# A change to a kernel

A Trainium2 kernel in Tile. Each change is traced through the code before it is run; then its result is given, and at the end why.

## The inputs

From the reference program:

~~~python
D_MODEL = 1024
BATCH = 1
SEQ = 256
DEPTH = 2
CTX_LEN = 256
GRID_W = 64
EPS = 1e-6
A_WIDTH = D_MODEL // 4
A_HEADS = 4
A_HEAD_DIM = A_WIDTH // A_HEADS
CHUNK = 128
B_WIDTH = D_MODEL // 2
B_HEADS = 4
B_V_DIM = B_WIDTH // B_HEADS
B_QK_DIM = B_V_DIM // 2
ROPE_AXIS_DIM = B_QK_DIM // 2
ROPE_THETA = 10000.0
Q_BLOCK = 128
C_WIDTH = D_MODEL // 4
C_CONV = 31
MIX_WIDTH = A_WIDTH + B_WIDTH + C_WIDTH
QK_COLS = B_HEADS * 2 * B_QK_DIM
COL_A = 0
COL_Q = COL_A + 2 * A_WIDTH
COL_K = COL_Q + QK_COLS
COL_V = COL_K + QK_COLS
COL_C = COL_V + B_WIDTH
IN_COLS = COL_C + 2 * C_WIDTH
D_FF = ((8 * D_MODEL // 3 + 127) // 128) * 128
FFN_CONV = 3
F32 = jnp.float32
CHUNK_2 = 64
HEAD_DIM = 64
ROT_DIM = HEAD_DIM // 4
ROPE_THETA_2 = 500000.0
N_HEADS_A = 6
N_HEADS_B = 5
N_HEADS_C = 5
WIDTH_A = N_HEADS_A * HEAD_DIM
WIDTH_B = N_HEADS_B * HEAD_DIM
WIDTH_C = N_HEADS_C * HEAD_DIM
MIX_WIDTH_2 = WIDTH_A + WIDTH_B + WIDTH_C
IDX_HEADS = 8
IDX_DIM = 64
TOPK_MAX = 256
def setup_inputs(seed=0):
    out = dict(first_inputs(seed))
    for name, value in second_inputs(seed + 1).items():
        if name != "x":
            out[name + "_2"] = value
    return out
def setup_inputs(seed=0):
    import zlib
    import numpy as np
    out = dict(_drawn_inputs(seed))
    spreads = {}
    factors = {'ln_v_g': 3.315,
     'ln_v_b': 7.24,
     'b_s': 7.297,
     'q_norm_g': 5.54,
     'k_norm_g': 5.204,
     'conv_b': 8.0,
     'ln_c_g': 4.159,
     'ln_c_b': 8.0,
     'ffn_conv_b': 4.86,
     'ada_b_2': 5.612,
     'norm1_g_2': 5.146,
     'rel_bias_2': 4.992,
     'norm2_g_2': 3.903}
    for name, (base, spread) in spreads.items():
        noise = np.random.default_rng([zlib.crc32(name.encode()), seed]).standard_normal(out[name].shape)
        drawn = base * np.exp(spread * noise) if base else spread * noise
        out[name] = __import__('jax').numpy.asarray(drawn.astype(out[name].dtype))
    for name, factor in factors.items():
        out[name] = (out[name] * factor).astype(out[name].dtype)
    return out
~~~

## The kernel

This version passes the check below. Parts that the changes do not touch are left out, as marked.

~~~python
import math
from contextlib import ExitStack, contextmanager
import numpy as np
import concourse.bass as bass
import concourse.tile as tile
from concourse import mybir
F32 = mybir.dt.float32
F32R = mybir.dt.float32r
I32 = mybir.dt.int32
AF = mybir.ActivationFunctionType
ALU = mybir.AluOpType
AX = mybir.AxisListType
PSUM = bass.MemoryType.PSUM
D = 1024
NC = 8
DFF = 2816
EPS = 1e-6
NEG = -1e30
GELU_C = math.sqrt(2.0 / math.pi)
GROUPS = ((0, 8), (8, 8), (16, 6))
TMQ_W = (256, 256, 80, 256, 256, 256)
TMV_W = (256, 256, 256, 256)
# ... lines 23 to 35 left out
CM1_N = _o
CP2 = {}
_o = 0
for _n, _w in (("b_mod", 48), ("n1", 8), ("n2", 8), ("bfm", 34)):
    CP2[_n] = (_o, _o + _w)
    _o += _w
CP2_N = _o
C0_N = 128 + 128 + 128 + 8
C1_N = 512 + 384
INV1 = np.asarray([1065353216, 1058010522, 1050798235, 1043732615, 1036831949, 1030116803, 1023510242, 1016180025,
                   1008981770, 1001931932, 995049015, 988353832, 981668463, 974350870, 967166815, 960132947],
                  np.uint32).view(np.float32)
INV2 = np.asarray([0x3F800000, 0x3E4693AF, 0x3D1A08C8, 0x3BEEF74E, 0x3AB95D22, 0x398FC8F8, 0x385F10C4, 0x372D07A7],
                  np.uint32).view(np.float32)
LATE_CONV = 600
ORDER = {0: "q0 k0 v0 q1 s k1 s v1 s c0 s c1 t s a0 s a1 f s g f f f s f f n f f f f".split(),
         1: "q0 k0 v0 q1 s k1 s v1 c0 s c1 t a0 a1 s g n".split()}
FILL_MIX, FILL_OUT, FILL_DOWN = 0, {("a", 0): 2, ("a", 1): 2, ("b", 0): 2, ("b", 1): 2}, 2
FILL_PAIR0 = (0, 1, 1, 1, 1, 0, 0, 0, 0, 0, 0)
DOTS = {("a", 0): [(("a", 1), f) for f in range(48)],
        ("a", 1): [(("b", 0), f) for f in range(12, 44)],
        ("b", 0): [(("b", 1), f) for f in range(4, 44)]}
WI = "q0 k0 v0 q1 k1 v1 c0 c1 a0 a1".split()
DOT_PAIR = {("a", 0): 5, ("a", 1): 4, ("b", 0): 4}
class Kern:
    def __init__(self, nc, tc, A, out, dbg=None):
        self.nc, self.tc, self.A, self.out = nc, tc, A, out
        self.dbg = dbg or {}
        self.uid = 0
    def nm(self, s):
        self.uid += 1
        return f"{s}_{self.uid}"
    def T(self, pool, shape, tag, dt=F32, bufs=None):
        kw = {} if bufs is None else {"bufs": bufs}
        return pool.tile(shape, dt, tag=tag, name=self.nm(tag), **kw)
    def P(self, tag):
        return self.ps[tag].tile([128, 512], F32, tag=tag, name=self.nm("ps" + tag))
    def probe(self, name, ap):
        if name in self.dbg:
            self.nc.sync.dma_start(self.dbg[name], ap)
    def act(self, out, in_, func, **kw):
        self.nc.scalar.activation(out, in_, func, **kw)
    def ts(self, out, in0, s1, s2=None, op0=ALU.mult, op1=None):
        if s2 is None:
            self.nc.vector.tensor_scalar(out, in0, s1, None, op0=op0)
        else:
            self.nc.vector.tensor_scalar(out, in0, s1, s2, op0=op0, op1=op1)
    def tt(self, out, a, b, op):
        self.nc.vector.tensor_tensor(out, a, b, op=op)
    def stt(self, out, in0, s, in1, op0, op1):
        self.nc.vector.scalar_tensor_tensor(out, in0, s, in1, op0=op0, op1=op1)
    def mm(self, out, lhsT, rhs, start, stop):
        self.nc.tensor.matmul(out, lhsT, rhs, start=start, stop=stop)
    def tr(self, out, in_):
        self.nc.tensor.transpose(out, in_, self.ident[:])
    @contextmanager
    def late(self, by):
        p = self.tc.cur_priority
        self.tc.cur_priority = p + by
        yield
        self.tc.cur_priority = p + (self.tc.cur_priority - p - by)
    def rsqrt(self, x, n, pool=False):
        y = self.T(self.small, [128, n], f"rs_y{n}")
        a = self.T(self.small, [128, n], f"rs_a{n}")
        t = self.T(self.small, [128, n], f"rs_t{n}")
        self.ts(y[:].bitcast(I32), x.bitcast(I32), -0.5, float(0x5F3759DF), ALU.mult, ALU.add)
        if pool:
            g = self.nc.gpsimd
            g.tensor_scalar(t[:], x, -0.5, None, op0=ALU.mult)
            for _ in range(3):
                g.tensor_tensor(a[:], y[:], y[:], op=ALU.mult)
                g.tensor_tensor(a[:], a[:], t[:], op=ALU.mult)
                g.tensor_scalar(a[:], a[:], 1.5, None, op0=ALU.add)
                g.tensor_tensor(y[:], y[:], a[:], op=ALU.mult)
            return y
        self.ts(t[:], x, -0.5)
        for _ in range(3):
            self.tt(a[:], y[:], y[:], ALU.mult)
            self.tt(a[:], a[:], t[:], ALU.mult)
            self.stt(y[:], a[:], 1.5, y[:], ALU.add, ALU.mult)
        return y
    def load_units(self, n):
        while self.loaded < min(n, self.wend):
            src, kc, w, kind = self.wlist[self.loaded]
            pieces, o = [], 0
            shapes = [(kc, 128)] * (w // 128) if kind == "c" else [(4, w)] * (kc // 4)
            for nk, nw in shapes:
                raw = self.T(self.rawp, [128, nk, nw], "raw")
# ... lines 124 to 126 left out
                if kind not in ("c", "k"):
                    pieces.append(raw)
                    continue
                hi = self.T(self.hlp, [128, nk, nw], "whi", F32R)
                lo = self.T(self.hlp, [128, nk, nw], "wlo", F32R)
                hv, lv = hi[:].rearrange("p k w -> p (k w)"), lo[:].rearrange("p k w -> p (k w)")
                self.act(hv, rv, AF.Copy)
                self.tt(lv, rv, hv.bitcast(F32), ALU.subtract)
                pieces.append((hi, lo))
            self.units.append((pieces, kc))
            self.loaded += 1
    def unit(self, mod=False):
        i = self.used
        assert (self.wlist[i][3] not in ("c", "k")) == mod, (i, self.wlist[i][3])
        self.load_units(i + 1 + self.ahead)
        self.used += 1
        u = self.units[i]
        self.units[i] = None
        return u
    def mm_fm(self, ps, unit, c0, rhs, kcs=None, parts=None, order=None, first=True, last=True):
        pieces, kc = unit
        hi, lo = pieces[c0 // 128]
        lst = []
        for k in range(kc):
            if kcs is not None and k not in kcs:
                continue
            rows = slice(0, 128) if parts is None or k not in parts else parts[k]
            lst.append((hi[rows, k, :], lo[rows, k, :], *rhs(k, rows)))
        if order is not None:
            lst = [lst[i] for i in order]
        n = len(lst)
        for i, (wh, wl, rh, rl) in enumerate(lst):
            self.mm(ps, wh, rh, first and i == 0, False)
            self.mm(ps, wh, rl, False, False)
            self.mm(ps, wl, rh, False, last and i == n - 1)
    def mm_tm(self, ps, unit, lhs):
        pieces, kc = unit
        for k in range(kc):
            hi, lo = pieces[k // 4]
            hh, hl = lhs(k)
            self.mm(ps, hh, hi[:, k % 4, :], k == 0, False)
            self.mm(ps, hl, hi[:, k % 4, :], False, False)
            self.mm(ps, hh, lo[:, k % 4, :], False, k == kc - 1)
    def mod_calc(self, key, u, halves, tag="md"):
        _, stat, modT, cp = self.mods[key]
        ps = self.P(tag)
# ... lines 173 to 183 left out
        self.tt(m, m, cp[0][:, b0:b0 + 2].unsqueeze(2).to_broadcast([128, 2, 2]), ALU.add)
    def dots(self, n):
        dotq, cond, pool = self.dot_of
        for _ in range(min(n, len(dotq))):
            key, f = dotq.pop(0)
            _, _, modT, cp = self.mods[key]
            w = self.T(pool, [128, D], "dw", bufs=2)
            self.nc.sync.dma_start(w[:], self.A["wmt"][2 * (key[0] == "b") + key[1] - 1, f])
            ss = (0, 1) if key[0] == "a" and f < 16 else (0,)
            for s in ss:
                j = w if s == ss[-1] else self.T(pool, [128, D], "dw", bufs=2)
                self.nc.vector.tensor_tensor_reduce(j[:], w[:], cond[2 if key[0] == "b" else s][:], 1.0, 0.0, ALU.mult,
                                                    ALU.add, accum_out=modT[:, f, s:s + 1])
            b = cp[0][:, cp[1] + f:cp[1] + f + 1]
            self.ts(modT[:, f, 0:len(ss)], modT[:, f, 0:len(ss)], b, op0=ALU.add)
    def fill(self, n):
        for _ in range(n):
            if self.used < len(self.wlist) and self.wlist[self.used][3] not in ("c", "k"):
                key, u = self.wlist[self.used][3]
                self.mod_calc(key, u, self.unit(mod=True)[0])
    def sq_add(self, s, c):
        x = self.x[s][:, c, :]
        if c == 0:
            self.acc[s] = self.T(self.tmp, [128, 256], "acc", bufs=2)
            self.act(self.acc[s][:], x, AF.Square)
        else:
            sq = self.T(self.tmp, [128, 256], "t1")
            self.act(sq[:], x, AF.Square)
            self.tt(self.acc[s][:], self.acc[s][:], sq[:], ALU.add)
    def norm_rb(self, s):
        acc = self.acc[s]
        ps = self.P("tp")
        for b in range(2):
            self.mm(ps[:, b:b + 1], acc[:, 128 * b:128 * b + 128], self.ones[:, 0:1], True, True)
        t = self.T(self.small, [128, 2], "nst")
        self.ts(t[:], ps[:, 0:2], 1.0 / D, EPS, ALU.mult, ALU.add)
        r = self.rsqrt(t[:], 2)
        dg = self.T(self.tmp, [128, 2, 128], "t1")
        for b in range(2):
            self.ts(dg[:, b, :], self.ident[:], r[:, b:b + 1])
        pb = self.P("tp")
        self.mm(pb[:, 0:256], self.ones[:], dg[:].rearrange("p b t -> p (b t)"), True, True)
        return pb
    def norm(self, streams, key, gcol, sh, sc, h, step=8):
        modT = self.mods[key][2]
        cp = self.mods[key][3][0]
        pbs = [self.rb.pop(s, None) or self.norm_rb(s) for s in streams]
        a = {s: self.T(self.small, [128, 8], "nA") for s in streams}
        for c in range(NC):
            for i, s in enumerate(streams):
                if c % step == 0:
                    self.stt(a[s][:, c:c + step], modT[:, 8 * sc + c:8 * sc + c + step, s], 1.0,
                             cp[:, gcol + c:gcol + c + step], ALU.add, ALU.mult)
                u = self.T(self.tmp, [128, 256], "t1")
                hi = h[:, c, 0, 256 * i:256 * i + 256]
                lo = h[:, c, 1, 256 * i:256 * i + 256]
                shc = modT[:, 8 * sh + c, s:s + 1]
                self.stt(u[:], self.x[s][:, c, :], a[s][:, c:c + 1], pbs[i][:, 0:256], ALU.mult, ALU.mult)
                self.act(hi, u[:], AF.Identity, bias=shc)
                self.stt(lo, u[:], shc, hi.bitcast(F32), ALU.add, ALU.subtract)
    def resid(self, ps, streams, key, g, m):
        modT = self.mods[key][2]
        for i, s in enumerate(streams):
            x = self.x[s][:, m, :]
            self.stt(x, ps[:, 256 * i:256 * i + 256], modT[:, 8 * g + m, s:s + 1], x, ALU.mult, ALU.add)
    def split(self, hi, lo, src, scale):
        self.act(hi, src, AF.Copy, scale=scale)
        self.stt(lo, src, scale, hi.bitcast(F32), ALU.mult, ALU.subtract)
    def layer1(self, l):
        nc, tc = self.nc, self.tc
        key = ("a", l)
        last = l == 1
        streams = (0,) if last else (0, 1)
        T = 256 * len(streams)
        lam_init = 0.8 - 0.6 * math.exp(-0.3 * l)
        cp = self.cp[key]
        W = lambda n: slice(*CP1[n])
        M = lambda n: slice(*CM1[n])
        h = self.T(self.hp, [128, 8, 2, 512], "h", F32R)
        self.norm((0, 1), key, CP1["n1"][0], 0, 1, h, step=2 if l == 0 else 8)
        if l == 0:
            self.probe("h0", h[:].bitcast(F32))
        with ExitStack() as es:
            mp = es.enter_context(tc.tile_pool(name=f"mix{l}", bufs=1))
            t2 = es.enter_context(tc.tile_pool(name=f"mixt{l}", bufs=1))
            w2 = lambda n=512: self.T(t2, [128, n], "w2", bufs=self.nw2)
            wE = lambda: self.T(t2, [128, 512], "wE", bufs=self.nwE)
            mixA = self.T(mp, [128, 2, 2, T], "mixA", F32R)
            mixB, mixC = {}, []
            cm = self.T(mp, [128, 256], "cm")
            nc.scalar.dma_start(cm[:], self.A["cm1"][l, :, 0:256])
            cma = self.T(mp, [128, CM1_N - 512], "cma")
            nc.scalar.dma_start(cma[:], self.A["cm1"][l, :, 512:CM1_N])
            MA = lambda n: slice(CM1[n][0] - 512, CM1[n][1] - 512)
            lam = self.T(self.small, [128, 4], "lam")
            lt = w2()
# ... lines 280 to 283 left out
            self.act(lam[:, 2:4], lam[:, 0:2], AF.Exp)
            self.tt(lam[:, 0:1], lam[:, 2:3], lam[:, 3:4], ALU.subtract)
            self.ts(lam[:, 1:2], lam[:, 0:1], lam_init, -1.0, ALU.add, ALU.mult)
            gl = self.T(self.small, [128, 1], "gl")
# ... lines 288 to 308 left out
            def conv_in(c):
                u = self.unit()
                pa, pg = self.P("mm"), self.P("mm")
                self.mm_fm(pa[:, 0:T], u, 0, fm)
                self.mm_fm(pg[:, 0:T], u, 128, fm)
                th = w2()
                self.act(th[:, 0:T], pg[:, 0:T], AF.Tanh, scale=0.5)
                self.stt(cbuf[:, c, :, 15:271], th[:, 0:T].rearrange("p (s t) -> p s t", s=nS), 1.0,
                         pa[:, 0:T].rearrange("p (s t) -> p s t", s=nS), ALU.add, ALU.mult)
# ... lines 318 to 320 left out
            def qk(w, u0, npair, dst):
                u = self.unit()
                for pr in range(npair):
# ... lines 324 to 335 left out
                    self.tt(qn[:].rearrange("p (g d) -> p g d", d=64), qs[:].rearrange("p (g d) -> p g d", d=64),
                            r[:].unsqueeze(2).to_broadcast([128, 8, 64]), ALU.mult)
                    qr, sc = qn, qkg[:, 0:1] if w == "q" else qkg[:, 1:2]
                    if pr == 0:
                        qr, sc = w2(), -0.125 if w == "q" else 1.0
                        q4 = qn[:].rearrange("p (b g d) -> p b g d", b=2, d=64)
                        m2 = sq
# ... lines 343 to 358 left out
            def vproj(u0):
                if not Vt:
                    Vt.append(self.T(mp, [128, 4, 512], "V"))
                V = Vt[0]
                u = self.unit()
                for pr in range(2):
                    ps = self.P("mm")
                    for b in range(2):
                        self.mm_tm(ps[:, 256 * b:256 * b + 256], u, tmb(2 * pr + b))
                    self.act(V[:, 2 * pr:2 * pr + 2, 256 * u0:256 * u0 + 256],
                             ps[:].rearrange("p (b d) -> p b d", b=2), AF.Copy)
            def attn(u0, qb):
# ... lines 371 to 375 left out
                V = Vt[0]
                for i in range(2):
                    hd = 2 * u0 + i
                    E = []
# ... lines 380 to 420 left out
            def gelu2(dst, ps):
                t = w2()
                th = w2()
                n = dst.shape[-1]
                self.act(t[:, 0:n], ps, AF.Square, scale=math.sqrt(0.044715))
                self.stt(t[:, 0:n], t[:, 0:n], 1.0, ps, ALU.add, ALU.mult)
                self.act(th[:, 0:n], t[:, 0:n], AF.Tanh, scale=GELU_C)
                self.stt(dst, th[:, 0:n], 1.0, ps, ALU.add, ALU.mult)
# ... lines 429 to 449 left out
            def gm_u():
                u2 = gm["u"] = self.T(mp, [128, 2, T], "u2")
                u = self.unit()
                for c in range(2):
                    ps = self.P("mm")
                    self.mm_fm(ps[:, 0:T], u, 128 * c, fm)
                    gelu2(u2[:, c, :], ps[:, 0:T])
            wsv = cma[:, MA("ws")].rearrange("p (h t) -> p h t", h=4)
            bsv = cma[:, MA("bs")].rearrange("p (c t) -> p c t", c=2)
            def gate():
# ... lines 460 to 467 left out
                for c in range(2):
# ... lines 469 to 478 left out
                    self.stt(gb[:, 0:T], gb[:, 0:T], 0.5, u2[:, c, :], ALU.mult, ALU.mult)
                    self.split(mixA[:, c, 0, :], mixA[:, c, 1, :], gb[:, 0:T], 1.0)
            cyb = []
            def conv_taps():
                cy = self.T(mp, [128, 2, T], "cy")
                cyb.append(cy)
                for k in range(31):
                    for c in range(2):
                        yv = cy[:, c, :].rearrange("p (s t) -> p s t", s=nS)
                        iv = cbuf[:, c, :, k:k + 256]
                        if k == 0:
                            bias = cp[:, CP1["cb"][0] + c:CP1["cb"][0] + c + 1]
                            self.ts(yv, iv, cw[:, c, 0:1], bias, ALU.mult, ALU.add)
                        else:
                            self.stt(yv, iv, cw[:, c, k:k + 1], yv, ALU.mult, ALU.add)
            def conv_norm():
# ... lines 495 to 497 left out
                for pr in range(nS):
# ... lines 499 to 511 left out
                    for b in range(2):
                        self.ts(cn[:, 2 * pr + b, :], ps[:, 256 * b:256 * b + 256], mv[:, b, 0:1], r[:, b:b + 1],
                                ALU.subtract, ALU.mult)
                for c in range(2):
                    ps = self.P("tp")
# ... lines 517 to 522 left out
                    self.stt(z[:, 0:T], th[:, 0:T], 1.0, z[:, 0:T], ALU.add, ALU.mult)
                    self.split(mixC[0][:, c, 0, :], mixC[0][:, c, 1, :], z[:, 0:T], 0.5)
            todo = [(u0, qb) for u0 in range(2) for qb in range(2 * nS)]
            before = []
            def step():
                cur = attn(*todo.pop(0))
                if before:
                    attn_fin(*before.pop())
                before.append(cur)
            for w in ORDER[l]:
                if w[0] in "qk":
                    qk(w[0], int(w[1]), nS if w[0] == "q" else 2, qT if w[0] == "q" else kT)
                elif w[0] == "v":
                    vproj(int(w[1]))
                elif w[0] == "c":
                    conv_in(int(w[1]))
                elif w == "t":
                    with self.late(LATE_CONV):
                        conv_taps()
                elif w == "f":
                    self.fill(1)
                else:
                    {"s": step, "a0": gm_v, "a1": gm_u, "g": gate, "n": conv_norm}[w]()
            attn_fin(*before.pop())
            assert not todo
            if l == 0:
                self.probe("qT", qT[:])
                self.probe("kT", kT[:])
                self.probe("V", Vt[0][:])
            mk = {0: (mixA, 0), 1: (mixA, 1), 2: (mixB[0], 0), 3: (mixB[0], 1), 4: (mixB[1], 0), 5: (mixB[1], 1),
                  6: (mixC[0], 0), 7: (mixC[0], 1)}
            mx = lambda k, rows: tuple(mk[k][0][rows, mk[k][1], j, :] for j in range(2))
            for q in range(4):
                u = self.unit()
                for i in range(2):
                    m = 2 * q + i
                    ps = self.P("mm")
                    self.mm_fm(ps[:, 0:T], u, 128 * i, mx, order=(0, 1, 6, 7, 2, 3, 4, 5))
                    self.resid(ps, streams, key, 2, m)
                    for s in streams:
                        self.sq_add(s, m)
        self.fill(FILL_OUT[key])
        if l == 0:
            self.probe("xmid", self.x[0][:])
            self.probe("xcmid", self.x[1][:])
        self.ffn(key, streams, CP1["n2"][0], conv=True)
    def ffn(self, key, streams, gcol, conv):
        nc, tc = self.nc, self.tc
        nS = len(streams)
        T = 256 * nS
        cp = self.cp[key]
        h = self.T(self.hp, [128, 8, 2, T], "h", F32R)
        self.norm(streams, key, gcol, 3, 4, h)
        fm = lambda k, rows: (h[rows, k, 0, :], h[rows, k, 1, :])
        with ExitStack() as es:
            fp = es.enter_context(tc.tile_pool(name=self.nm("ffn"), bufs=1))
            w2 = lambda: self.T(fp, [128, T], "w2", bufs=self.nf2)
            hids = {}
            dotq = list(DOTS.get(key, ()))
            cond = {}
            self.dot_of = (dotq, cond, fp)
            def dot_prep():
                for i in sorted({2 if k[0] == "b" else i for k, _ in dotq for i in range(2)}):
                    cr = self.T(fp, [128, D], "dw", bufs=2)
                    ct = cond[i] = self.T(fp, [128, D], f"ct{i}")
                    nc.scalar.dma_start(cr[:], self.A["crep"][:, i, :])
                    self.act(ct[:], cr[:], AF.Tanh, scale=0.5)
                    self.stt(ct[:], ct[:], 1.0, cr[:], ALU.add, ALU.mult)
                    self.act(ct[:], ct[:], AF.Copy, scale=0.5)
            def pairs(g):
                c0, n = GROUPS[g]
                if nS == 2:
                    hid, p0 = self.T(fp, [128, n, 2, T], "hid", F32R, bufs=2), 0
                else:
                    hid, p0 = hids[0] if hids else self.T(fp, [128, 22, 2, T], "hid", F32R), c0
                hids[g] = hid
                for p in range(n // 2):
                    ug = self.unit()
                    pg = []
                    for i in range(2):
                        ps = self.P("mm")
                        self.mm_fm(ps[:, 0:T], ug, 128 * i, fm)
                        c = c0 + 2 * p + i
                        y, th = w2(), w2()
                        if conv:
                            o, b = CP1["fw"][0] + 3 * c, CP1["fb"][0] + c
                            self.act(y[:], ps[:, 0:T], AF.Identity, scale=cp[:, o + 1:o + 2], bias=cp[:, b:b + 1])
                            yv = y[:].rearrange("p (s t) -> p s t", s=nS)
                            pv = ps[:, 0:T].rearrange("p (s t) -> p s t", s=nS)
                            self.stt(yv[:, :, 1:256], pv[:, :, 0:255], cp[:, o:o + 1], yv[:, :, 1:256], ALU.mult, ALU.add)
                            self.stt(yv[:, :, 0:255], pv[:, :, 1:256], cp[:, o + 2:o + 3], yv[:, :, 0:255], ALU.mult, ALU.add)
                            self.act(th[:], y[:], AF.Tanh, scale=0.5)
                            self.stt(y[:], th[:], 1.0, y[:], ALU.add, ALU.mult)
                        else:
                            self.act(th[:], ps[:, 0:T], AF.Tanh, scale=0.5)
                            self.stt(y[:], th[:], 1.0, ps[:, 0:T], ALU.add, ALU.mult)
                        pg.append(y)
                    uv = self.unit()
                    for i in range(2):
                        ps = self.P("sc")
                        self.mm_fm(ps[:, 0:T], uv, 128 * i, fm)
                        y = pg[i]
                        self.tt(y[:], y[:], ps[:, 0:T], ALU.mult)
                        self.split(hid[:, p0 + 2 * p + i, 0, :], hid[:, p0 + 2 * p + i, 1, :], y[:], 0.5)
                    if key == ("a", 0):
                        self.fill(FILL_PAIR0[c0 // 2 + p])
                    if c0 // 2 + p == 0:
                        dot_prep()
                    else:
                        self.dots(DOT_PAIR.get(key, 0))
            def down(g):
                hid = hids[g]
                hd = lambda k, rows: (hid[rows, k, 0, :], hid[rows, k, 1, :])
                for q in range(4):
                    u = self.unit()
                    for i in range(2):
                        ps = self.P("mm")
                        self.mm_fm(ps[:, 0:T], u, 128 * i, hd)
                        self.resid(ps, streams, key, 5, 2 * q + i)
                        if g == 2:
                            for s in streams:
                                self.sq_add(s, 2 * q + i)
            def down_all():
                hid = hids[0]
                for q in range(4):
                    us = [self.unit() for _ in range(3)]
                    for i in range(2):
                        ps = self.P("mm")
                        for g in range(3):
                            c0 = GROUPS[g][0]
                            hd = lambda k, rows: (hid[rows, c0 + k, 0, :], hid[rows, c0 + k, 1, :])
                            self.mm_fm(ps[:, 0:T], us[g], 128 * i, hd, first=g == 0, last=g == 2)
                        self.resid(ps, streams, key, 5, 2 * q + i)
                        self.sq_add(0, 2 * q + i)
            if nS == 2:
                pairs(0)
                pairs(1)
                down(0)
                pairs(2)
                down(1)
                down(2)
            else:
                pairs(0)
                pairs(1)
                pairs(2)
                down_all()
            self.fill(FILL_DOWN)
            assert not dotq
    def layer2(self, l):
        nc, tc = self.nc, self.tc
        key = ("b", l)
        cp = self.cp[key]
        h = self.T(self.hp, [128, 8, 2, 256], "h", F32R)
        self.norm((0,), key, CP2["n1"][0], 0, 1, h)
        fm = lambda k, rows: (h[rows, k, 0, :], h[rows, k, 1, :])
        tmb = lambda b: (lambda k: (h[:, k, 0, 128 * b:128 * b + 128], h[:, k, 1, 128 * b:128 * b + 128]))
        with ExitStack() as es:
            mp = es.enter_context(tc.tile_pool(name=f"bm{l}", bufs=1))
            w2 = lambda: self.T(mp, [128, 512], "w2", bufs=self.nb2)
            tmq = self.T(mp, [128, 2, 1360], "tmq")
            tmv = self.T(mp, [128, 2, 1024], "tmv")
            bfm = self.T(mp, [128, 34], "bfm")
            self.ts(bfm[:, 0:5], cp[:, CP2["bfm"][0]:CP2["bfm"][0] + 5], 0.125)
            self.ts(bfm[:, 5:10], cp[:, CP2["bfm"][0] + 5:CP2["bfm"][0] + 10], 1.0)
            self.ts(bfm[:, 10:34], cp[:, CP2["bfm"][0] + 10:CP2["bfm"][0] + 34], 0.5)
            def tproj(dst, off, w, boff):
                br = self.T(mp, [128, 256], "br", bufs=2)
                nc.scalar.dma_start(br[:, 0:w], self.A["brow"][l, :, boff:boff + w])
                u = self.unit()
                ps = self.P("mm")
                for b in range(2):
                    self.mm_tm(ps[:, 256 * b:256 * b + w], u, tmb(b))
                self.tt(dst[:, :, off:off + w], ps[:].rearrange("p (b w) -> p b w", b=2)[:, :, 0:w],
                        br[:, 0:w].unsqueeze(1).to_broadcast([128, 2, w]), ALU.add)
# ... lines 697 to 700 left out
            def rope(v, H):
                cs = self.rope2[:, 0, :, :].unsqueeze(2).to_broadcast([128, 2, H, 8])
                sn = self.rope2[:, 1, :, :].unsqueeze(2).to_broadcast([128, 2, H, 8])
                x1, x2 = v[:, :, :, 0:8], v[:, :, :, 8:16]
                t = [w2()[:, 0:16 * H].rearrange("p (b h d) -> p b h d", b=2, d=8) for _ in range(4)]
                self.tt(t[0], x1, cs, ALU.mult)
                self.tt(t[1], x2, sn, ALU.mult)
                self.tt(t[2], x2, cs, ALU.mult)
                self.tt(t[3], x1, sn, ALU.mult)
                self.tt(x1, t[0], t[1], ALU.subtract)
                self.tt(x2, t[2], t[3], ALU.add)
            rope(tmq[:, :, 0:512].rearrange("p b (h d) -> p b h d", d=64), 8)
# ... lines 713 to 725 left out
            self.act(kiT, pt[:, 0:256], AF.Copy)
            def transp(dst, c0, n, src0, scale):
                pt = self.P("tp")
                for c in range(n):
                    for b in range(2):
                        self.tr(pt[:, 256 * c + 128 * b:256 * c + 128 * b + 128],
                                tmq[:, b, src0 + 128 * (c0 + c):src0 + 128 * (c0 + c) + 128])
                self.act(dst[:, c0:c0 + n, :], pt[:, 0:256 * n].rearrange("p (c t) -> p c t", c=n), AF.Copy, scale=scale)
            transp(qiT, 0, 2, 0, 1.0)
            transp(qiT, 2, 2, 0, 1.0)
# ... lines 736 to 743 left out
            for t in range(2):
# ... lines 745 to 748 left out
                for rnd in range(4 // per):
# ... lines 750 to 755 left out
                    for p in range(2):
                        rel = w2()
                        self.act(rel[:], pss[p][:], AF.Relu)
                        for i in range(per):
                            hd = 2 * (rnd * per + i) + p
                            rv = rel[:, nk * i:nk * i + nk]
                            if done == 0:
                                self.ts(av, rv, wi[:, t, hd:hd + 1], 0.0, ALU.mult, ALU.add)
                            else:
                                self.stt(av, rv, wi[:, t, hd:hd + 1], av, ALU.mult, ALU.add)
                            done += 1
# ... lines 767 to 796 left out
            U = self.c1[:, 0:512].rearrange("p (b t) -> p b t", b=2)
# ... lines 798 to 821 left out
            def pair(slot, heads):
# ... lines 823 to 829 left out
                for p in range(2):
# ... lines 831 to 849 left out
                    self.act(e[:, 0:384], pt[:, 0:384], AF.Copy)
                    v0 = tmv[:, 0, voff:voff + 64]
                    v1 = tmv[:, 1, voff:voff + 64]
                    pr = po[64 * p:64 * p + 64, :]
                    self.mm(pr[:, 0:128], v0, e[:, 0:128], True, True)
                    self.mm(pr[:, 128:256], v0, e[:, 128:256], True, False)
                    self.mm(pr[:, 128:256], v1, e[:, 256:384], False, True)
                self.act(ot[:, slot, 0, :], po[:, 0:256], AF.Copy)
                self.tt(ot[:, slot, 1, :], po[:, 0:256], ot[:, slot, 0, :].bitcast(F32), ALU.subtract)
            for c in range(3):
                pair(c, [(qaT[:, c, :], kaT[:, c, :], 64 * (2 * c + p), msk) for p in range(2)])
# ... lines 861 to 866 left out
            def dmask(hd):
                bl = w2()
                for b in range(2):
                    self.ts(bl[:, 128 * b:128 * b + 128], self.ones[:], nlf[:, b, hd:hd + 1])
                pF = self.P("tp")
                self.mm(pF[:, 0:256], bl[:, 0:128], U[:, 0, :], True, False)
                self.mm(pF[:, 0:256], bl[:, 128:256], U[:, 1, :], False, True)
                dm = self.T(mp, [128, 384], "dm", bufs=2)
                for t in range(2):
                    sl = slice(128 * t, 128 * t + 128 * (t + 1))
                    self.stt(dm[:, sl], pF[:, 0:128 * (t + 1)], Fq[:, t, hd:hd + 1], cmask[:, sl], ALU.add, ALU.add)
                return dm
            for c in range(2):
                pair(5 + c, [(qkT[:, 2 + c, :], qkT[:, 7 + c, :], 704 + 64 * (2 * c + p), dmask(2 * c + p)) for p in range(2)])
# ... lines 881 to 884 left out
            for q in range(12):
# ... lines 886 to 889 left out
                for i in range(2):
                    c = 2 * q + i
                    self.act(gt[:, c, :], ps[:, 256 * i:256 * i + 256], AF.Tanh, scale=0.5, bias=bfm[:, 10 + c:11 + c])
            self.fill(FILL_MIX)
            yt = self.T(self.hp, [128, 8, 2, 256], "h", F32R)
            of = lambda k, rows: (ot[rows, k, 0, :], ot[rows, k, 1, :])
            lo_, hi_ = {7: slice(0, 64)}, {7: slice(64, 128)}
            for q in range(4):
                u = self.unit()
                for i in range(2):
# ... lines 900 to 907 left out
                    self.stt(tb[:], gt[:, 8 + m, :], 1.0, pB[:, 0:256], ALU.add, ALU.mult)
                    self.tt(ta[:], ta[:], tb[:], ALU.add)
                    tb = self.T(self.tmp, [128, 256], "t1")
                    self.stt(tb[:], gt[:, 16 + m, :], 1.0, pC[:, 0:256], ALU.add, ALU.mult)
                    self.tt(ta[:], ta[:], tb[:], ALU.add)
                    self.split(yt[:, m, 0, :], yt[:, m, 1, :], ta[:], 0.5)
            yf = lambda k, rows: (yt[rows, k, 0, :], yt[rows, k, 1, :])
            for q in range(4):
                u = self.unit()
                for i in range(2):
                    m = 2 * q + i
                    ps = self.P("mm")
                    self.mm_fm(ps[:, 0:256], u, 128 * i, yf)
                    self.resid(ps, (0,), key, 2, m)
                    self.sq_add(0, m)
        self.fill(FILL_OUT[key])
        if l == 0:
            self.probe("x2mid", self.x[0][:])
        self.ffn(key, (0,), CP2["n2"][0], conv=False)
    def rope_tables(self):
        nc = self.nc
        pos = self.T(self.cst, [128, 2], "pos", I32)
        nc.scalar.dma_start(pos[:], self.A["pos"])
        pf = self.T(self.cst, [128, 2], "posf")
        nc.vector.tensor_copy(pf[:], pos[:])
        ang = self.T(self.cst, [128, 2, 8], "ang")
        self.rope2 = self.T(self.cst, [128, 2, 2, 8], "rope2")
        for b in range(2):
            self.ts(ang[:, b, :], self.inv2, pf[:, b:b + 1])
        n = self.T(self.cst, [128, 2, 8], "rn")
        r = self.T(self.cst, [128, 2, 2, 8], "rr")
        MAGIC = 12582912.0
        self.ts(n[:], ang[:], 1.0 / (2 * math.pi))
        self.ts(n[:], n[:], MAGIC, op0=ALU.add)
        self.ts(n[:], n[:], -MAGIC, op0=ALU.add)
        c1 = 6.28125
        rem = 2 * math.pi - c1
        c2 = math.floor(rem * 2 ** 19) / 2 ** 19
        c3 = math.floor((rem - c2) * 2 ** 30) / 2 ** 30
        c4 = rem - c2 - c3
        rs = r[:, 1, :, :]
        self.stt(rs, n[:], -c1, ang[:], ALU.mult, ALU.add)
        for c in (c2, c3, c4):
            self.stt(rs, n[:], -c, rs, ALU.mult, ALU.add)
# ... lines 952 to 955 left out
        PI = 3.1415925
# ... lines 957 to 959 left out
    def run(self, upto=None):
        nc, tc, A = self.nc, self.tc, self.A
        with ExitStack() as es:
            pool = lambda n, **k: es.enter_context(tc.tile_pool(name=n, **k))
# ... lines 964 to 968 left out
            self.ps = {"mm": pool("psmm", bufs=2, space=PSUM), "sc": pool("pssc", bufs=2, space=PSUM),
                       "at": pool("psat", bufs=1, space=PSUM),
                       "tp": pool("pstp", bufs=2, space=PSUM), "md": pool("psmd", bufs=1, space=PSUM)}
            cst = self.cst
            c3 = self.T(cst, [128, 3, 8], "c3")
            nc.scalar.dma_start(c3[:], A["c3"])
            c0 = self.T(cst, [128, C0_N], "c0")
            nc.scalar.dma_start(c0[:], A["c0"])
            b1 = es.enter_context(ExitStack())
            xcp = b1.enter_context(tc.tile_pool(name="xcp", bufs=1))
            self.x = [self.T(p, [128, 8, 256], "x") for p in (self.xp, xcp)]
            for s in range(2):
                nc.scalar.dma_start(self.x[s][:], A["xs"][s])
            self.ident = c0[:, 0:128]
            self.rope1 = c0[:, 128:384]
            self.inv2 = c0[:, 384:392]
            self.ones = self.T(cst, [128, 128], "ones")
            nc.vector.memset(self.ones[:], 1.0)
# ... lines 987 to 1002 left out
            modq = [((b, l), u) for b in "ab" for l in range(2) for u in range(24) if ((b, l), 2 * u) not in dotted][8:]
            def md(n):
                for _ in range(min(n, len(modq))):
                    (b, l), u = modq.pop(0)
                    self.wlist.append((A["wm1" if b == "a" else "wm2"][l, u], 8, 256, ((b, l), u)))
            def wt(src, kind="c", kc=8, w=256):
                self.wlist.append((src, kc, w, kind))
            self.wlist, self.units, self.loaded, self.used = [], [], 0, 0
            def ffn_units(b, l):
                g, v, d0, d1 = A[f"fg{b}"][l], A[f"fv{b}"][l], A[f"fd{b}"][l], A[f"fe{b}"][l]
                def prs(gi):
                    for p in range(GROUPS[gi][0] // 2, (GROUPS[gi][0] + GROUPS[gi][1]) // 2):
                        wt(g[p])
                        wt(v[p])
                        if (b, l) == ("a", 0):
                            md(FILL_PAIR0[p])
                def dn(gi):
                    for q in range(4):
                        wt(d0[gi, q]) if gi < 2 else wt(d1[q], kc=6)
                if (b, l) == ("a", 0):
                    prs(0), prs(1), dn(0), prs(2), dn(1), dn(2)
                else:
                    prs(0), prs(1), prs(2)
                    for q in range(4):
                        wt(d0[0, q]), wt(d0[1, q]), wt(d1[q], kc=6)
                md(FILL_DOWN)
            marks = []
            for l in range(2):
                for w in ORDER[l]:
                    if w in WI:
                        wt(A["wi1"][l, WI.index(w)], "c" if w in ("c0", "c1", "a1") else "k")
                    elif w == "f":
                        md(1)
                for q in range(4):
                    wt(A["wo1"][l, q])
                md(FILL_OUT[("a", l)])
                ffn_units("a", l)
                marks.append(len(self.wlist))
            for l in range(2):
                o = 0
                for w in TMQ_W + TMV_W:
                    wt(A["wt2"][l, :, 8 * o:8 * (o + w)], "k", 8, w)
                    o += w
                for q in range(17):
                    wt(A["wf2"][l, q])
                md(FILL_MIX)
                for q in range(4):
                    wt(A["wb2"][l, q])
                for q in range(4):
                    wt(A["wo2"][l, q])
                md(FILL_OUT[("b", l)])
                ffn_units("b", l)
                marks.append(len(self.wlist))
            assert not modq
            nc.scalar.dma_start(self.cp[("a", 1)][:], A["cp1"][1])
            self.acc, self.rb = [None, None], {}
            with tc.tile_pool(name="start", bufs=8) as sp:
                order = (0, 4, 1, 5, 2, 6, 3, 7)
                for i, u in enumerate(order):
                    raw = self.T(sp, [128, 8, 256], "sraw")
                    nc.sync.dma_start(raw[:].rearrange("p k w -> p (k w)"), A["wm1"][0, u])
                    self.mod_calc(("a", 0), u, (raw[:, 0:4, :], raw[:, 4:8, :]), ("md", "mm", "sc")[i % 3])
                for s in range(2):
                    for c in range(NC):
# ... lines 1067 to 1069 left out
            ring = lambda n, b: tc.tile_pool(name=n, bufs=b, side="right")
            self.hp = b1.enter_context(tc.tile_pool(name="hp1", bufs=1))
# ... lines 1072 to 1074 left out
            for l in range(2):
# ... lines 1076 to 1078 left out
                self.mods[("b", l)] = (A["wm2"][l], st2, mt, (cp, 0))
            with ring("raw0", 3) as self.rawp, ring("hl0", 4) as self.hlp:
                self.ahead, self.wend = 1, marks[0]
                self.layer1(0)
            self.probe("x0", self.x[0][:])
            self.probe("xc0", self.x[1][:])
            if upto == "L0":
                return
            cst = self.cst = pool("cst2", bufs=1, side="right")
            self.c1 = self.T(cst, [128, C1_N], "c1")
            nc.scalar.dma_start(self.c1[:], A["c1"])
            fg = self.T(cst, [128, 8], "fg")
            nc.scalar.dma_start(fg[:], A["fg"])
# ... lines 1092 to 1097 left out
            if upto == "L1":
                return
            b1.close()
            self.hp = pool("hp2", bufs=1)
            for l in range(2):
                self.layer2(l)
                self.probe(f"x{2 + l}", self.x[0][:])
                if upto == f"B{l}":
                    return
            pb = self.norm_rb(0)
            for c in range(NC):
# ... lines 1109 to 1111 left out
def _fm(v):
    v = np.asarray(v)
    return np.ascontiguousarray(np.moveaxis(v.reshape(v.shape[:-1] + (-1, 128)), -1, 0))
def _units(w, kind="c"):
    K, N = w.shape
    if kind == "k":
        u = w.reshape(K // 128, 128, N // 256, 256).transpose(2, 1, 0, 3)
    else:
        u = w.reshape(K // 128, 128, N // 256, 2, 128).transpose(2, 1, 3, 0, 4)
    return np.ascontiguousarray(u.reshape(N // 256, 128, (K // 128) * 256))
def _rep(v):
    v = np.asarray(v).reshape(-1)
    return np.broadcast_to(v, (128, v.size))
def layout(I):
    f32 = np.float32
    A = {}
    perm = np.arange(64).reshape(2, 2, 16).transpose(1, 0, 2).reshape(-1)
    swap = np.concatenate([perm[32:], perm[:32]])
    ident = np.eye(128, dtype=f32)
    inv = INV1
    t = np.arange(256)
    ang = np.stack([(t // 64).astype(f32)[:, None] * inv, (t % 64).astype(f32)[:, None] * inv], 1).astype(f32)
    cos, sin = np.cos(ang).astype(f32).reshape(256, 32), np.sin(ang).astype(f32).reshape(256, 32)
    cosf = np.concatenate([cos, cos], 1).reshape(2, 128, 64).transpose(1, 0, 2).reshape(128, 128)
    sinf = np.concatenate([-sin, sin], 1).reshape(2, 128, 64).transpose(1, 0, 2).reshape(128, 128)
    A["c0"] = np.concatenate([ident, cosf, sinf, np.broadcast_to(INV2, (128, 8))], 1)
    U = (t[:, None] <= t[None, :]).astype(f32).reshape(2, 128, 256).transpose(1, 0, 2).reshape(128, 512)
# ... lines 1139 to 1150 left out
    for l in range(2):
# ... lines 1152 to 1154 left out
        cp.append(np.concatenate([_fm(I["b_mod"][l]), _fm(I["norm1_g"][l]), _fm(I["norm2_g"][l]), cw, _fm(I["conv_b"][l]),
                                  _fm(I["ln_c_g"][l]), _fm(I["ln_c_b"][l]), _fm(I["subln_g"][l]), _fm(I["ln_v_g"][l]),
                                  _fm(I["ln_v_b"][l]), np.tile(qg[perm], 2)[:, None], np.tile(kg[perm], 2)[:, None], fw,
# ... lines 1158 to 1168 left out
    Q, K, V = 512 + qk, 1024 + qk, seg(1536, 512)
# ... lines 1170 to 1176 left out
    def ffn(b, wg, wv, wd):
        A["fg" + b] = np.stack([_units(wg[l]) for l in range(2)])
        A["fv" + b] = np.stack([_units(wv[l]) for l in range(2)])
        A["fd" + b] = np.stack([np.stack([_units(wd[l][1024 * g:1024 * g + 1024]) for g in range(2)]) for l in range(2)])
        A["fe" + b] = np.stack([_units(wd[l][2048:]) for l in range(2)])
# ... lines 1182 to 1214 left out
def kernel(**inputs):
# ... lines 1216 to 1221 left out
    A = {n: nc.dram_tensor(f"in_{n}", a.shape, _mybir.dt.from_np(a.dtype), kind="ExternalInput").ap()
         for n, a in arrays.items()}
    out = nc.dram_tensor("out", (8, 128, 256), F32, kind="ExternalOutput").ap()
# ... lines 1225 to 1230 left out
~~~

## The check

Each version is built for the chip and then run in the instruction-level simulator with its race detector on. The run must end, and the outputs must be finite and agree with the reference within bounds. A version can fail by a data race, a semaphore race, a deadlock, NaN or inf, wrong values, a read of memory that it has not written, or a refusal by the build. The simulator fills memory that was never written with NaN and refuses most reads of bytes that still belong to an earlier tile. Tile gives a tile its slot at its first write; tiles of one tag take their slots in the order in which the code first writes them, while other ready work may be reordered; a deadlock over slots is found when the kernel is built.

## Change 1, to the kernel above

~~~diff
--- before.py
+++ after.py
@@ -48,13 +48,13 @@
 INV2 = np.asarray([0x3F800000, 0x3E4693AF, 0x3D1A08C8, 0x3BEEF74E, 0x3AB95D22, 0x398FC8F8, 0x385F10C4, 0x372D07A7],
                   np.uint32).view(np.float32)
 LATE_CONV = 600
-ORDER = {0: "q0 k0 v0 q1 s k1 s v1 s c0 s c1 t s a0 s a1 f s g f f f s f f n f f f f".split(),
+ORDER = {0: "q0 k0 v0 q1 s k1 s v1 s c0 s c1 t s a0 s a1 f s g f f f s f f n f f f f f f".split(),
          1: "q0 k0 v0 q1 s k1 s v1 c0 s c1 t a0 a1 s g n".split()}
 FILL_MIX, FILL_OUT, FILL_DOWN = 0, {("a", 0): 2, ("a", 1): 2, ("b", 0): 2, ("b", 1): 2}, 2
-FILL_PAIR0 = (0, 1, 1, 1, 1, 0, 0, 0, 0, 0, 0)
+FILL_PAIR0 = (0, 1, 1, 0, 0, 0, 0, 0, 0, 0, 0)
 DOTS = {("a", 0): [(("a", 1), f) for f in range(48)],
-        ("a", 1): [(("b", 0), f) for f in range(12, 44)],
-        ("b", 0): [(("b", 1), f) for f in range(4, 44)]}
+        ("a", 1): [(("b", 0), f) for f in range(8, 40)],
+        ("b", 0): [(("b", 1), f) for f in range(40)]}
 WI = "q0 k0 v0 q1 k1 v1 c0 c1 a0 a1".split()
 DOT_PAIR = {("a", 0): 5, ("a", 1): 4, ("b", 0): 4}
 class Kern:
@@ -77,13 +77,12 @@
         self.nc.scalar.activation(out, in_, func, **kw)
     def ts(self, out, in0, s1, s2=None, op0=ALU.mult, op1=None):
         if s2 is None:
-            self.nc.vector.tensor_scalar(out, in0, s1, None, op0=op0)
-        else:
-            self.nc.vector.tensor_scalar(out, in0, s1, s2, op0=op0, op1=op1)
+            return self.nc.vector.tensor_scalar(out, in0, s1, None, op0=op0)
+        return self.nc.vector.tensor_scalar(out, in0, s1, s2, op0=op0, op1=op1)
     def tt(self, out, a, b, op):
-        self.nc.vector.tensor_tensor(out, a, b, op=op)
+        return self.nc.vector.tensor_tensor(out, a, b, op=op)
     def stt(self, out, in0, s, in1, op0, op1):
-        self.nc.vector.scalar_tensor_tensor(out, in0, s, in1, op0=op0, op1=op1)
+        return self.nc.vector.scalar_tensor_tensor(out, in0, s, in1, op0=op0, op1=op1)
     def mm(self, out, lhsT, rhs, start, stop):
         self.nc.tensor.matmul(out, lhsT, rhs, start=start, stop=stop)
     def tr(self, out, in_):
@@ -220,7 +219,7 @@
         r = self.rsqrt(t[:], 2)
         dg = self.T(self.tmp, [128, 2, 128], "t1")
         for b in range(2):
-            self.ts(dg[:, b, :], self.ident[:], r[:, b:b + 1])
+            self.chain = self.ts(dg[:, b, :], self.ident[:], r[:, b:b + 1])
         pb = self.P("tp")
         self.mm(pb[:, 0:256], self.ones[:], dg[:].rearrange("p b t -> p (b t)"), True, True)
         return pb
@@ -240,7 +239,7 @@
                 shc = modT[:, 8 * sh + c, s:s + 1]
                 self.stt(u[:], self.x[s][:, c, :], a[s][:, c:c + 1], pbs[i][:, 0:256], ALU.mult, ALU.mult)
                 self.act(hi, u[:], AF.Identity, bias=shc)
-                self.stt(lo, u[:], shc, hi.bitcast(F32), ALU.add, ALU.subtract)
+                self.normed = self.stt(lo, u[:], shc, hi.bitcast(F32), ALU.add, ALU.subtract)
     def resid(self, ps, streams, key, g, m):
         modT = self.mods[key][2]
         for i, s in enumerate(streams):
@@ -261,6 +260,9 @@
         M = lambda n: slice(*CM1[n])
         h = self.T(self.hp, [128, 8, 2, 512], "h", F32R)
         self.norm((0, 1), key, CP1["n1"][0], 0, 1, h, step=2 if l == 0 else 8)
+        if l:
+            with tc.issue_after(self.chain.ins):
+                self.fill(FILL_DOWN)
         if l == 0:
             self.probe("h0", h[:].bitcast(F32))
         with ExitStack() as es:
@@ -561,7 +563,6 @@
                     self.resid(ps, streams, key, 2, m)
                     for s in streams:
                         self.sq_add(s, m)
-        self.fill(FILL_OUT[key])
         if l == 0:
             self.probe("xmid", self.x[0][:])
             self.probe("xcmid", self.x[1][:])
@@ -573,6 +574,8 @@
         cp = self.cp[key]
         h = self.T(self.hp, [128, 8, 2, T], "h", F32R)
         self.norm(streams, key, gcol, 3, 4, h)
+        with self.tc.issue_after(self.chain.ins):
+            self.fill(FILL_OUT[key])
         fm = lambda k, rows: (h[rows, k, 0, :], h[rows, k, 1, :])
         with ExitStack() as es:
             fp = es.enter_context(tc.tile_pool(name=self.nm("ffn"), bufs=1))
@@ -626,10 +629,11 @@
                         self.split(hid[:, p0 + 2 * p + i, 0, :], hid[:, p0 + 2 * p + i, 1, :], y[:], 0.5)
                     if key == ("a", 0):
                         self.fill(FILL_PAIR0[c0 // 2 + p])
-                    if c0 // 2 + p == 0:
-                        dot_prep()
-                    else:
-                        self.dots(DOT_PAIR.get(key, 0))
+                    with tc.issue_after(self.normed.ins):
+                        if c0 // 2 + p == 0:
+                            dot_prep()
+                        else:
+                            self.dots(DOT_PAIR.get(key, 0))
             def down(g):
                 hid = hids[g]
                 hd = lambda k, rows: (hid[rows, k, 0, :], hid[rows, k, 1, :])
@@ -666,7 +670,6 @@
                 pairs(1)
                 pairs(2)
                 down_all()
-            self.fill(FILL_DOWN)
             assert not dotq
     def layer2(self, l):
         nc, tc = self.nc, self.tc
@@ -674,6 +677,8 @@
         cp = self.cp[key]
         h = self.T(self.hp, [128, 8, 2, 256], "h", F32R)
         self.norm((0,), key, CP2["n1"][0], 0, 1, h)
+        with tc.issue_after(self.chain.ins):
+            self.fill(FILL_DOWN)
         fm = lambda k, rows: (h[rows, k, 0, :], h[rows, k, 1, :])
         tmb = lambda b: (lambda k: (h[:, k, 0, 128 * b:128 * b + 128], h[:, k, 1, 128 * b:128 * b + 128]))
         with ExitStack() as es:
@@ -920,7 +925,6 @@
                     self.mm_fm(ps[:, 0:256], u, 128 * i, yf)
                     self.resid(ps, (0,), key, 2, m)
                     self.sq_add(0, m)
-        self.fill(FILL_OUT[key])
         if l == 0:
             self.probe("x2mid", self.x[0][:])
         self.ffn(key, (0,), CP2["n2"][0], conv=False)
@@ -1025,7 +1029,8 @@
                     prs(0), prs(1), prs(2)
                     for q in range(4):
                         wt(d0[0, q]), wt(d0[1, q]), wt(d1[q], kc=6)
-                md(FILL_DOWN)
+                if (b, l) != ("b", 1):
+                    md(FILL_DOWN)
             marks = []
             for l in range(2):
                 for w in ORDER[l]:
~~~

### Trace

1. Hunks in order.
- `ORDER[0]` gains two `f`. `FILL_PAIR0` drops from four ones to two. `DOTS` ranges become 8..39 for ("b",0) and 0..39 for ("b",1).
- `ts`, `tt`, `stt` return the instruction.
- `norm_rb` stores `self.chain`; `norm` stores `self.normed`.
- `layer1` for l=1 and `layer2` gain `fill(FILL_DOWN)` after their first norm, inside `issue_after`.
- `fill(FILL_OUT[key])` moves from the two layer bodies into `ffn`, after its norm.
- `dot_prep` and `dots` go inside `issue_after(self.normed.ins)`.
- `fill(FILL_DOWN)` at the end of `ffn` is removed; `md(FILL_DOWN)` is skipped for ("b",1).
- Touched: the `md` PSUM tag, `raw` tags, `modT` columns, the order of `wlist`.

2. Does the number of mod units still close at `assert not modq`? Unit u gives columns f=2u and 2u+1. The set `dotted` is built in an unprinted line; its use by `2 * u` shows that it names dot columns.
- After the change ("a",0) has u 8..23 once the first eight are dropped: 16. ("a",1) has none. ("b",0) keeps u 0..3 and 20..23: 8. ("b",1) keeps u 20..23: 4. Total 28.
- Calls: 12 `f`, 2 out, 2 pair, 2 down make 18. ("a",1) adds 4 (22), ("b",0) adds 4 (26), ("b",1) adds 2 (28). The queue is empty.

3. Is every `modT` column written before its first read in layer ("a",0)?
- The mix takes u 8..19, so f 16..39: gate 2 (16..23), shift 3 (24..31) and scale 4 (32..39). The ffn norm therefore has its columns although `FILL_OUT` now follows it.
- Gate 5 (40..47) needs u 20..23. `fill(FILL_OUT)` gives 20 and 21, pairs p=1 and p=2 give 22 and 23, all before `down(0)`. Closed by `FILL_PAIR0 = (0, 1, 1, 0, ...)`.

4. The other layers.
- ("a",1): 48 dots at 5 per pair over ten pairs after `dot_prep`: 50 places, enough.
- ("b",0): f 0..3 from u 0,1 at the start of `layer1(1)`; f 4..7 from u 2,3 in the ("a",1) ffn; f 8..39 by 32 dots, with 40 places. f 40..43 from u 20,21 at the start of `layer2(0)`, f 44..47 from u 22,23 in its ffn, before `down_all`.
- ("b",1): f 0..39 by 40 dots in exactly 40 places; f 40..47 from the last four fills, before `down_all`. `assert not dotq` holds in all.

5. Does the order of consumption match `wlist`? `wt(A["wo1"]...)`, `md(FILL_OUT)`, `ffn_units` matches output projection, norm, fill, pairs. The two units at the end of `ffn_units` now go to the next layer's start, before `wi1` or `wt2`. The kind assertion in `unit` holds. In ("b",1) nothing is left.

6. Can `issue_after` make a cycle? `chain` is the last diagonal build in `norm_rb`; `normed` is the last vector op of `norm`. The blocks enclose later code only. The load's `self.tt(lv, rv, ...)` inside a fill is also held behind `chain`. The chain needs `acc`, `ident`, `small` and `tmp` tiles and no weight loaded in that fill, so no edge comes back. The held dots use `w`, `cond` and `modT`; the norm reads another key's `modT`. No cycle on the printed lines. `tc` is a local in every function using it bare, and `self.tc` is used before the ffn block.

7. Which pool holds the raw tile that the moved fill reads? Layer 0 runs in
`with ring("raw0", 3) as self.rawp, ring("hl0", 4) as self.hlp:` with `self.ahead, self.wend = 1, marks[0]`.
`marks.append(len(self.wlist))` follows `ffn_units`, so `marks[0]` includes the two `FILL_DOWN` mod units. Let the last down unit (`d1[3]`) have index i. Then i+1 and i+2 are the mod units m0 and m1, and `marks[0]` is i+3.

8. Trip for unit i in `down(2)`, q=3: `self.load_units(i + 1 + self.ahead)` is `load_units(i+2)`. `min(i+2, i+3)` is i+2, so the loop goes through index i+1. Thus m0 is loaded now: two `raw` tiles of [128, 4, 256], 4096 bytes a partition each, from `raw0`. Kind is a mod key, so `pieces.append(raw)` keeps the raw tiles themselves. Before the change, `self.fill(FILL_DOWN)` at the end of `ffn` took m0 and m1 within this `with`. That line is gone.

9. The `with` then exits, `raw0` and `hl0` close, and m0 stays in `self.units`. Next comes `cst = self.cst = pool("cst2", bufs=1, side="right")`, on the side `ring` uses, and `nc.scalar.dma_start(self.c1[:], A["c1"])`, 896 floats or 3584 bytes a partition. The rings for later layers are in left-out lines; `raw0` cannot be the pool there, since its context has ended.

10. In `layer1(1)` the first trip of `fill(2)` has `used` = i+1. `unit(mod=True)` finds m0 already loaded, may load m1 and beyond elsewhere, and returns `self.units[i+1]`, the two `raw0` tiles. `mod_calc` (partly left out) takes that piece list as its weight, so the read is of tiles in a closed pool, whose bytes have been given to later allocations such as `c1` and the next rings.

11. Could this still come out right? If the release of the m0 tiles waited for the late reads, `c1` would be held back, and the norm chain needs nothing printed from `cst2`, so no cycle would follow. If the release is settled at pool exit, the read meets `c1` or a new tile. `wend` exists to stop prefetch from crossing this boundary, and the removed fill kept it effective. The Trainium skill does not say how a read traced after its pool has closed is treated. The second unit, m1, is loaded under the new pool and is sound. The later moved fills, from ("a",1) into `layer2`, show no printed pool change for the weights.

12. Other spots: no new operand forms, so engine legality is unchanged. Pool sizes are unchanged. The `md` bank has one buffer and is reused in code order.

13. Weighing: counts, column coverage and issue edges close. What remains is m0: prefetched into `raw0` at the last `down(2)` unit, read by `mod_calc` after `raw0` is closed and its space reopened as `cst2`. The likely first failure is a read of bytes that belong to another tile; a slot deadlock or a refusal is a lesser possibility, and a pass needs the release to wait for the late read.

Verdict before the run: it reads memory that it has not written, or goes out of bounds (chance of passing: 32 in 100).

### Result

The version passed the check.

## Why change 1 passed

A near version read memory that it had not written, or went out of bounds:

~~~text
RuntimeError: Attempt to read data for sbuf tensor modb0_68_353 (id: 61) accessed memory that's partially uninitialized
~~~

From that version to this one:

~~~diff
--- before.py
+++ after.py
@@ -54,6 +54,6 @@
 FILL_PAIR0 = (0, 1, 1, 0, 0, 0, 0, 0, 0, 0, 0)
 DOTS = {("a", 0): [(("a", 1), f) for f in range(48)],
-        ("a", 1): [(("b", 0), f) for f in range(12, 44)],
-        ("b", 0): [(("b", 1), f) for f in range(4, 44)]}
+        ("a", 1): [(("b", 0), f) for f in range(8, 40)],
+        ("b", 0): [(("b", 1), f) for f in range(40)]}
 WI = "q0 k0 v0 q1 k1 v1 c0 c1 a0 a1".split()
 DOT_PAIR = {("a", 0): 5, ("a", 1): 4, ("b", 0): 4}
~~~

The easiest place to break is column coverage. `self.fill(FILL_DOWN)` now follows `self.norm((0,), key, CP2["n1"][0], 0, 1, h)` in `layer2`. By the code, that norm reads `modT` columns 0..7 (`8 * sh`, sh 0) and 8..15 (`8 * sc`, sc 1), so nothing the fill produces may lie in 0..15.

With the near version's `range(12, 44)`, layer ("b", 0) had mod units 0..5, 22 and 23. Units 0 and 1 came in `layer1(1)` and units 2 and 3 in that layer's `ffn`. Units 4 and 5, columns 8..11, came from the fill after the norm. The norm therefore read unwritten columns, which fits "partially uninitialized" on `modb0`; likely this read, as the message names only the tensor.

`range(8, 40)` has the dots of the ("a", 1) layer write columns 8..39. Units 0..3 write 0..7 by then. Only 40..47 remain, the gate that `down_all` reads after both fills. `range(40)` does the same for ("b", 1), whose shift columns 0..3 would otherwise also come after its norm (not run).

The total stays 28 units, so `assert not modq` holds.

On a chip. No chip run of this version is shown, and a pass in the simulator leaves that open.

The trace in hindsight. Steps 7 to 9 hold by the printed lines; step 10 went wrong, and step 13 and the verdict rest on it. The prefetch is real: `self.load_units(i + 1 + self.ahead)` brings the first of the two units into `raw0` before that pool closes. Step 10 then took the bytes as "given to later allocations", assuming without a check that closing the pool frees them while a read is still to come. In Tile a release depends on all of a tile's accessors, and scheduling happens when the context ends, so the late read in `mod_calc` likely holds back reuse. Step 11 named this possibility, yet step 13 ranked the read as the first failure. The passing run shows no refusal of that read.

Step 4 has correct counts but is incomplete: it lists when columns 0..47 are written and sets only the gate against its reader. It never sets `layer2`'s first norm, which reads 0..15, against the fill now placed after it. That comparison was the real risk, and the printed `DOTS` and `norm` lines decide it.

To carry over. When a fill is moved past a norm, list the exact columns that norm reads and check that each is written by an earlier fill or dot, not only that unit totals match. Before predicting a stale read from a closed Tile pool, check whether the release waits for the late accessor.
